# A change to a kernel

A Trainium2 kernel in Tile for eight cores. Each change is traced through the code before it is run; then its result is given, and at the end why.

## The inputs

From the reference program:

~~~python
D_MODEL = 1024
BATCH = 1
SEQ = 512
DEPTH = 1
PLE_DIM = 256
EPS = 1e-6
GLA_HEADS = 4
GLA_DK = D_MODEL // 2 // GLA_HEADS
GLA_DV = D_MODEL // GLA_HEADS
GLA_RANK = 16
GLA_TAU = 16.0
GLA_CHUNK = 64
GLA_QK_W = GLA_HEADS * GLA_DK
GLA_V_W = GLA_HEADS * GLA_DV
ATT_GROUPS = ((128, 1), (512, 4), (2048, 16))
ATT_HEADS_PER_GROUP = 4
ATT_HEAD_DIM = 128
N_ATT_GROUPS = len(ATT_GROUPS)
N_ATT_HEADS = N_ATT_GROUPS * ATT_HEADS_PER_GROUP
ATT_W = ATT_HEADS_PER_GROUP * ATT_HEAD_DIM
ATT_BLOCK = 128
REL_BUCKETS = 32
REL_MAX_DIST = 2048
D_FF = 4 * D_MODEL
NEG_INF = -1e30
SPLIT_SIZES = (GLA_QK_W, GLA_QK_W, GLA_V_W, GLA_V_W, GLA_RANK,
               N_ATT_GROUPS * 3 * ATT_W, 2 * D_MODEL)
IN_COLS = sum(SPLIT_SIZES)
kernel_name = "hybrid_gla_dilated_attn_gated_block"
_drawn_inputs = setup_float32
def setup_float32(seed: int = 0) -> dict:
    key = jax.random.key(0)
    ks = jax.random.split(key, 20)
    def nrm(k, shape, scale):
        return jax.random.normal(k, shape, jnp.float32) * scale
    return {
        "x": nrm(ks[0], (BATCH, SEQ, D_MODEL), 1.0),
        "p": nrm(ks[1], (DEPTH, BATCH, SEQ, PLE_DIM), 1.0),
        "ln1": 1.0 + nrm(ks[2], (DEPTH, D_MODEL), 0.02),
        "w_in": nrm(ks[3], (DEPTH, D_MODEL, IN_COLS), D_MODEL ** -0.5),
        "w_a2": nrm(ks[4], (DEPTH, GLA_RANK, GLA_QK_W), GLA_RANK ** -0.5),
        "b_a": nrm(ks[5], (DEPTH, GLA_QK_W), 0.1),
        "gla_gn": 1.0 + nrm(ks[6], (DEPTH, GLA_V_W), 0.02),
        "w_o_gla": nrm(ks[7], (DEPTH, GLA_V_W, D_MODEL), GLA_V_W ** -0.5),
        "w_o_attn": nrm(ks[8], (DEPTH, ATT_W, D_MODEL), ATT_W ** -0.5),
        "w_out": nrm(ks[9], (DEPTH, D_MODEL, D_MODEL), D_MODEL ** -0.5),
        "ln2": 1.0 + nrm(ks[10], (DEPTH, D_MODEL), 0.02),
        "w_mlp1": nrm(ks[11], (DEPTH, D_MODEL, D_FF), D_MODEL ** -0.5),
        "w_mlp2": nrm(ks[12], (DEPTH, D_FF, D_MODEL), D_FF ** -0.5),
        "ln3": 1.0 + nrm(ks[13], (DEPTH, D_MODEL), 0.02),
        "w_pp": nrm(ks[14], (DEPTH, PLE_DIM, D_MODEL), PLE_DIM ** -0.5),
        "w_pg": nrm(ks[15], (DEPTH, D_MODEL, D_MODEL), D_MODEL ** -0.5),
        "rel_bias": nrm(ks[16], (REL_BUCKETS, N_ATT_HEADS), 0.5),
        "ln_f": 1.0 + nrm(ks[17], (D_MODEL,), 0.02),
    }
def setup_float32(seed=0):
    import zlib
    import numpy as np
    out = dict(_drawn_inputs(seed))
    spreads = {}
    factors = {'ln1': 4.029,
     'b_a': 3.896,
     'gla_gn': 8.0,
     'ln2': 12.282,
     'ln3': 200.0,
     'ln_f': 23.689,
     'rel_bias': 2.988,
     'p': 8.0,
     'w_pp': 8.0,
     'w_pg': 8.0}
    for name, (base, spread) in spreads.items():
        noise = np.random.default_rng([zlib.crc32(name.encode()), seed]).standard_normal(out[name].shape)
        drawn = base * np.exp(spread * noise) if base else spread * noise
        out[name] = __import__('jax').numpy.asarray(drawn.astype(out[name].dtype))
    for name, factor in factors.items():
        out[name] = (out[name] * factor).astype(out[name].dtype)
    return out
def setup_inputs():
    return {k: jnp.asarray(v).astype(jnp.bfloat16) for k, v in setup_float32(0).items()}
~~~

## The kernel

This version passes the check below. Parts that the changes do not touch are left out, as marked.

~~~python
from contextlib import ExitStack
import numpy as np
import ml_dtypes
from concourse import mybir, bass
BF = mybir.dt.bfloat16
F32 = mybir.dt.float32
AF = mybir.ActivationFunctionType
ALU = mybir.AluOpType
AX = mybir.AxisListType
EPS = 1e-6
NEG = -1e30
GROUPS = [list(range(8))]
def input_shard_spec():
    c = ("core_a", "core_b", "hbm")
    return {"w_mlp1": (None, None, c), "w_mlp2": (None, c, None)}
def _bucket(n):
    max_exact = 16
    nf = np.maximum(n, 1).astype(np.float32)
    large = max_exact + (np.log(nf / max_exact) / np.log(2048 / max_exact) * 16).astype(np.int32)
    large = np.minimum(large, 31)
    return np.where(n < max_exact, n, large).astype(np.int32)
def _bf(a):
    return np.asarray(a, dtype=np.float32).astype(ml_dtypes.bfloat16)
def _onehot_table():
    oh = np.zeros((33, 3, 384), np.float32)
    m = np.arange(384)
    delta = 255 - m
    for g in range(3):
        if g == 0:
            ok = (delta >= 0) & (delta <= 128)
            dist = np.maximum(delta, 0)
        elif g == 1:
            ok = (delta >= 0) & (delta <= 128)
            dist = np.maximum(delta, 0) * 4
        else:
            ok = (delta >= 0) & (delta <= 127) & (delta % 4 == 0)
            dist = np.maximum(delta, 0) * 4
        b = _bucket(dist)
        for i in range(384):
            if ok[i]:
                oh[b[i], g, i] = 1.0
            else:
                oh[32, g, i] = NEG
    return oh.reshape(33, 3 * 384)
def _perms():
    pm = np.zeros((128, 5, 128), np.float32)
    for r in range(4):
        for mcol in range(128):
            i = mcol % 32
            pm[127 - (4 * i + r), r, mcol] = 1.0
    for mcol in range(128):
        pm[127 - mcol, 4, mcol] = 1.0
    return pm.reshape(128, 640)
def kernel(tc, ins, outs):
    nc = tc.nc
    pid = nc.partition_id()
    h = pid % 4
    c_id = nc.inline_tensor(_bf(np.eye(128, dtype=np.float32)))
    c_pm = nc.inline_tensor(_bf(_perms()))
    c_oh = nc.inline_tensor(_bf(_onehot_table()))
    cm = np.zeros((128, 64), np.float32)
    for a in range(128):
        cm[a, (a % 64):] = 1.0
    c_mask = nc.inline_tensor(_bf(cm))
    ET = mybir.EngineType
    ENGS = {ET.SP, ET.Pool, ET.PE, ET.DVE, ET.Activation}
    with tc.sbuf_pool(name="sb", bufs=1) as sb, tc.sbuf_pool(name="wk", bufs=2) as wk, \
            tc.psum_pool(name="ps", bufs=8) as psp, tc.manual_schedule(engines=ENGS):
        def bank(dt=F32, shape=(128, 512)):
            return psp.tile(list(shape), dt, name="bank", tag="bank")
        class Acc:
            def __init__(self):
                self.first = None
            def mm(self, out, lhsT, rhs, stop=True, **kw):
                i = nc.tensor.matmul(out, lhsT, rhs, start=self.first is None, stop=stop, skip_group_check=True, **kw)
                if self.first is None:
                    self.first = i
                return i
        pre_pool = ExitStack()
        pp = pre_pool.enter_context(tc.sbuf_pool(name="pre", bufs=1))
        xt = [pp.tile([128, 1024], BF, name=f"xt{T}") for T in range(4)]
        ident = sb.tile([128, 128], BF, name="ident")
        lnv = sb.tile([24, 128], BF, name="lnv")
        oh = pp.tile([33, 1152], BF, name="oh")
        tab = pp.tile([33, 12], BF, name="tab")
        nc.vector.memset(tab[:], 1.0)
        def load_x(T):
            nc.sync.dma_start(out=xt[T][:], in_=ins["x"][0, 128 * T:128 * T + 128, :])
        def load_ln(i, src):
            nc.sync.dma_start(out=lnv[8 * i:8 * i + 8, :], in_=src.rearrange("(k p) -> k p", p=128))
        load_x(0)
        nc.sync.dma_start(out=ident[:], in_=c_id[:])
        load_ln(0, ins["ln1"][0])
        load_x(1)
        load_x(2)
        load_x(3)
        onesb = sb.tile([128, 128], BF, name="onesb")
        nc.vector.memset(onesb[:], 1.0)
        zz = sb.tile([128, 512], BF, name="zz")
        nc.vector.memset(zz[:], 0.0)
        eps = sb.tile([128, 1], F32, name="eps")
        nc.vector.memset(eps[:], EPS)
        ones32 = sb.tile([128, 128], F32, name="ones32")
        nc.vector.memset(ones32[:], 1.0)
        mhalf = sb.tile([128, 4], F32, name="mhalf")
        nc.vector.memset(mhalf[:], -0.5)
        sendO = sb.tile([128, 8, 2, 64], BF, name="sendO")
        sendG = sb.tile([128, 8, 4, 64], BF, name="sendG")
        def warm(n, width=512):
            wb = bank()
            for _ in range(n):
                nc.tensor.matmul(wb[:, 0:width], zz[:, 0:128], zz[:, 0:width], start=True, stop=True)
        nc.scalar.preload_act_table_set("natural_log_exp_and_others")
        tc.mark_branch_hint_location("arms", hint=pid // 4, engines=[ET.PE])
        warm(6)
        ss = sb.tile([128, 4], F32, name="ss")
        rs = sb.tile([128, 4], F32, name="rs")
        hT = pp.tile([128, 8, 512], BF, name="hT")
        identf = sb.tile([128, 128], F32, name="identf")
        lnT = sb.tile([128, 24], F32, name="lnT")
        def square(T, eng):
            junk = pp.tile([128, 1024], BF, name="junk", bufs=2)
            if eng == 0:
                return nc.scalar.activation(out=junk[:], in_=xt[T][:], func=AF.Square, accum_out=ss[:, T:T + 1])
            else:
                return nc.vector.scalar_tensor_tensor(out=junk[:], in0=xt[T][:], scalar=1.0, in1=xt[T][:],
                                               op0=ALU.mult, op1=ALU.mult, accum_out=ss[:, T:T + 1])
        def half(hb):
            pts = [bank(BF, (128, 4, 256)), bank(BF, (128, 4, 256))]
            for Tl in range(2):
                T = 2 * hb + Tl
                for k in range(8):
                    nc.tensor.transpose(pts[k // 4][:, k % 4, 128 * Tl:128 * Tl + 128], xt[T][:, 128 * k:128 * k + 128], ident[:])
            nc.vector.tensor_tensor(out=hT[:, 0:4, 256 * hb:256 * hb + 256], in0=pts[0][:],
                                    in1=lnT[:, 0:4].unsqueeze(2).broadcast_to([128, 4, 256]), op=ALU.mult)
            for k in range(4):
                ev = nc.scalar.activation(out=hT[:, 4 + k, 256 * hb:256 * hb + 256], in_=pts[1][:, k], func=AF.Copy,
                                          scale=lnT[:, 4 + k:5 + k])
            return ev
        negr = sb.tile([1, 128], BF, name="negr")
        nc.vector.memset(negr[:], NEG)
        ind0 = sb.tile([1, 128], BF, name="ind0")
        nc.vector.memset(ind0[:], 0.0)
        nc.vector.memset(ind0[:, 0:32], 1.0)
        rsb = pp.tile([128, 512], F32, name="rsb")
        def diagonals(vals, name):
            vh = wk.tile([128, 4], BF, name=name + "h", tag="vh", bufs=2)
            nc.vector.tensor_copy(out=vh[:], in_=vals[:])
            vl = wk.tile([128, 4], F32, name=name + "l", tag="vl", bufs=2)
            nc.vector.tensor_tensor(out=vl[:], in0=vals[:], in1=vh[:], op=ALU.subtract)
            dgs = []
            for part in (vals, vl):
                dg = wk.tile([128, 4, 128], BF, name=name, tag="dg", bufs=4)
                for T in range(4):
                    if part is vl and T < 2:
                        nc.scalar.activation(out=dg[:, T], in_=ident[:], func=AF.Copy, scale=vl[:, T:T + 1])
                    else:
                        nc.vector.tensor_scalar(out=dg[:, T], in0=ident[:], scalar1=part[:, T:T + 1], scalar2=None, op0=ALU.mult)
                dgs.append(dg)
            return dgs
        def spread_mm(dgs):
            bc = bank(F32, (128, 4, 128))
            for i, dg in enumerate(dgs):
                nc.tensor.matmul(bc[:], onesb[:], dg[:], start=i == 0, stop=i == 1)
            return bc
        def spread(vals, name):
            return spread_mm(diagonals(vals, name))
        def prefix():
            lnp = bank(BF, (128, 32))
            nc.tensor.transpose(lnp[:, 0:8], lnv[0:8, :], ident[0:8, 0:8])
            nc.vector.tensor_copy(out=lnT[:, 0:8], in_=lnp[:, 0:8])
            square(0, 0)
            square(1, 1)
            half(0)
            half(1)
            warm(5)
        def statistics(rest=True):
            square(2, 0)
            if rest:
                square(3, 1)
            nc.scalar.activation(out=rs[:], in_=ss[:], func=AF.Ln, scale=1.0 / 1024, bias=eps[:])
            nc.scalar.activation(out=rs[:], in_=rs[:], func=AF.Exp, scale=-0.5)
        nc.gpsimd.tensor_copy(out=identf[:], in_=ident[:])
        def spread_rs():
            bc = spread(rs, "dgr")
            nc.vector.tensor_copy(out=rsb[:], in_=bc[:].rearrange("p a b -> p (a b)"))
        wi = ins["w_in"][0].rearrange("(k p) n -> p k n", p=128)
        def proj_d(w, c0, width=128):
            ps = bank()
            for k in range(8):
                nc.tensor.matmul(ps[0:width, :], w[:, k, c0:c0 + width], hT[:, k, :], start=k == 0, stop=k == 7)
            return ps
        def wtile(name, shape):
            return sb.tile(shape, BF, name=name)
        def load(t, src, a0, a1, step=2):
            for a in range(a0, a1, step):
                nc.sync.dma_start(out=t[:, a:a + step], in_=src[:, a:a + step])
        def rows(nm):
            return ins[nm][0].rearrange("(k p) n -> p k n", p=128)
# ... lines 200 to 202 left out
        xo = sb.tile([64, 1024], BF, name="xo")
        po = sb.tile([64, 256], BF, name="po")
        def late_loads():
            nc.sync.dma_start(out=xo[:], in_=ins["x"][0][bass.ds(pid * 64, 64), :])
            nc.sync.dma_start(out=po[:], in_=ins["p"][0, 0][bass.ds(pid * 64, 64), :])
            load_ln(1, ins["ln2"][0])
            load_ln(2, ins["ln3"][0])
            load(wpp, rows("w_pp"), 0, 2)
            load(woa, rows("w_o_attn"), 0, 4)
            load(wog, rows("w_o_gla"), 0, 8)
            load(wout, rows("w_out"), 0, 6)
        def later_loads():
            load(wout, rows("w_out"), 6, 8)
            load(w1, rows("w_mlp1"), 0, 8, 4)
        prefix()
        recvG = sb.tile([128, 8, 4, 64], BF, name="recvG")
        recvO = sb.tile([128, 8, 2, 64], BF, name="recvO")
        pieces = [(0, 2), (2, 5), (5, 8)]
        sendX = [sb.tile([128, b - a, 64], BF, name=f"sendX{a}") for a, b in pieces]
        recvX = [sb.tile([128, 8, b - a, 64], BF, name=f"recvX{a}") for a, b in pieces]
# ... lines 223 to 225 left out
        with tc.If(pid >= 4, preferred_fallthrough_block=True, label="arms") as cmp:
            with tc.sbuf_pool(name="att", bufs=1) as ab:
                nc.sync.dma_start(out=tab[0:32, :], in_=ins["rel_bias"][:, :])
                nc.sync.dma_start(out=oh[:], in_=c_oh[:])
                hold = ab.tile([1, 8], F32, name="hold")
                nc.vector.memset(hold[:], 0.0)
                gps = []
                grow = ab.tile([12, 1152], BF, name="grow")
                scr = nc.dram_tensor("scr", [12, 1152], BF)
                sap = scr[:]
                wp = {}
                R = ab.tile([128, 512], BF, name="R")
                pm = ab.tile([128, 640], BF, name="pm")
                wv12 = ab.tile([128, 8, 2, 128], BF, name="wv12")
                order = [(0, 0), (0, 1), (1, 0), (1, 1), (2, 0), (2, 1), (0, 2), (1, 2), (2, 2)]
                def load_w(n0, n1):
                    for g, j in order[n0:n1]:
# ... lines 243 to 245 left out
                        else:
                            t = ab.tile([128, 8, 128], BF, name=f"w{g}{j}")
# ... lines 248 to 275 left out
                def qk(g, j):
                    ps = proj_d(wp[g, j], 0)
                    return ps
                def qk_out(g, j, ps):
                    t = ab.tile([128, 512], BF, name=f"p{g}{j}")
                    if j == 0:
                        nc.vector.scalar_tensor_tensor(out=t[:], in0=ps[:], scalar=128 ** -0.5, in1=rsb[:], op0=ALU.mult, op1=ALU.mult)
                        qT[g] = t
                    else:
                        nc.vector.tensor_tensor(out=t[:], in0=ps[:], in1=rsb[:], op=ALU.mult)
                        kT[g] = t
                statistics(False)
# ... lines 288 to 297 left out
                rsr = ab.tile([128, 4], F32, name="rsr")
                nc.vector.tensor_copy(out=rsr[:], in_=rsrp[:])
                PT = ab.tile([128, 4, 4, 128], BF, name="PT")
                negm = ab.tile([128, 4], F32, name="negm")
                Z = ab.tile([128, 4], F32, name="Z")
                Ps = []
                def scores(r):
                    S = bank()
# ... lines 306 to 319 left out
                    P = ab.tile([128, 512], BF, name="P", tag="P", bufs=4)
                    nc.scalar.activation(out=P[:], in_=S[:], func=AF.Exp, bias=negm[:, r:r + 1], accum_out=Z[:, r:r + 1])
                    Ps.append(P)
                def ptrans(r):
                    ptp = bank(BF, (128, 4, 128))
                    for c in range(4):
                        nc.tensor.transpose(ptp[:, c], Ps[r][:, 128 * c:128 * c + 128], ident[:])
                    if r % 2 == 0:
                        nc.vector.tensor_copy(out=PT[:, :, r, :], in_=ptp[:])
                    else:
                        nc.scalar.copy(out=PT[:, :, r, :], in_=ptp[:])
                V0 = ab.tile([128, 4, 128], BF, name="V0")
                V12 = ab.tile([128, 4, 2, 128], BF, name="V12")
# ... lines 333 to 344 left out
                rz = ab.tile([128, 4], F32, name="rz")
                rzb = ab.tile([128, 4, 128], F32, name="rzb")
# ... lines 347 to 381 left out
        with cmp.Else():
            with tc.sbuf_pool(name="gla", bufs=1) as ab:
                wq = ab.tile([128, 8, 128], BF, name="wq")
                nc.sync.dma_start(out=wq[:], in_=wi[:, :, bass.ds(h * 128, 128)])
                wa = ab.tile([128, 8, 32], BF, name="wa")
                nc.gpsimd.memset(wa[:], 0.0)
                nc.sync.dma_start(out=wa[:, :, 0:16], in_=wi[:, :, 3072:3088])
                wa2 = ab.tile([128, 128], BF, name="wa2")
# ... lines 390 to 392 left out
                wk_ = ab.tile([128, 8, 128], BF, name="wkk")
                nc.sync.dma_start(out=wk_[:], in_=wi[:, :, bass.ds(h * 128 + 512, 128)])
                ba = ab.tile([128, 1], BF, name="ba")
                nc.gpsimd.dma_start(out=ba[:], in_=ins["b_a"][0][bass.ds(h * 128, 128)].unsqueeze(1))
                cmask = ab.tile([128, 64], BF, name="cmask")
                nc.sync.dma_start(out=cmask[:], in_=c_mask[:])
                wv = ab.tile([128, 8, 256], BF, name="wv")
                nc.sync.dma_start(out=wv[:], in_=wi[:, :, bass.ds(h * 256 + 1024, 256)])
                wr = ab.tile([128, 8, 256], BF, name="wr")
                nc.sync.dma_start(out=wr[:], in_=wi[:, :, bass.ds(h * 256 + 2048, 256)])
                gn = ab.tile([128, 2], BF, name="gn")
                nc.gpsimd.dma_start(out=gn[:], in_=ins["gla_gn"][0][bass.ds(h * 256, 256)].rearrange("(s p) -> p s", p=128))
                wg = []
                for i in range(2):
                    t = ab.tile([128, 8, 256], BF, name=f"wg{i}")
# ... lines 408 to 410 left out
                baf = ab.tile([128, 1], F32, name="baf")
                nc.gpsimd.tensor_copy(out=baf[:], in_=ba[:])
                gnh = ab.tile([128, 2], F32, name="gnh")
                nc.gpsimd.tensor_scalar(out=gnh[:], in0=gn[:], scalar1=0.5, scalar2=1.0, op0=ALU.mult, op1=ALU.mult)
                seg = ab.tile([128, 512], F32, name="seg")
                nc.gpsimd.memset(seg[:], 1.0)
                nc.gpsimd.memset(seg[:, ::64], 0.0)
                ATs = ab.tile([128, 4, 128], BF, name="ATs")
                nc.gpsimd.memset(ATs[:], 0.0)
                koP = ab.tile([128, 2, 4, 128], BF, name="koP")
# ... lines 421 to 428 left out
                haT = ab.tile([128, 512], BF, name="haT")
                nc.vector.tensor_tensor(out=haT[:], in0=psa[:], in1=rsb[:], op=ALU.mult)
                psk = proj_d(wk_, 0)
                qn = ab.tile([128, 512], F32, name="qn")
# ... lines 433 to 435 left out
                v = ab.tile([128, 4, 256], BF, name="v")
                vps = []
                for T2 in range(2):
                    ps = bank(F32, (128, 2, 256))
                    acc = Acc()
                    for j in range(2):
                        T = 2 * T2 + j
                        for k in range(8):
                            acc.mm(ps[:, j], hT[:, k, 128 * T:128 * T + 128], wv[:, k, :], stop=k == 7)
                    vps.append(ps)
                def v_out(T):
                    nc.scalar.activation(out=v[:, T], in_=vps[T // 2][:, T % 2], func=AF.Copy, scale=rs[:, T:T + 1])
                t1 = ab.tile([128, 512], F32, name="t1")
                nc.scalar.activation(out=t1[:], in_=zp[:], func=AF.Abs, bias=baf[:])
                mn = ab.tile([128, 512], F32, name="mn")
# ... lines 451 to 454 left out
                B = ab.tile([128, 512], F32, name="B")
                nc.vector.tensor_tensor_scan(B[:], seg[:], mn[:], 0.0, ALU.mult, ALU.add)
                kn = ab.tile([128, 512], F32, name="kn")
                nc.vector.tensor_tensor(out=kn[:], in0=psk[:], in1=rsb[:], op=ALU.mult)
                Bv = B[:].rearrange("p (n c) -> p n c", c=64)
                eb = ab.tile([128, 512], F32, name="eb")
                nc.scalar.activation(out=eb[:], in_=B[:], func=AF.Exp, scale=1.0 / 16)
                enb = ab.tile([128, 512], F32, name="enb")
# ... lines 463 to 465 left out
                eo = ab.tile([128, 512], F32, name="eo")
# ... lines 467 to 472 left out
                qd = ab.tile([128, 512], BF, name="qd")
                nc.vector.tensor_tensor(out=qd[:], in0=qn[:], in1=eb[:], op=ALU.mult)
                kin = ab.tile([128, 512], BF, name="kin")
                nc.vector.tensor_tensor(out=kin[:], in0=kn[:], in1=enb[:], op=ALU.mult)
                kou = ab.tile([128, 512], BF, name="kou")
                nc.vector.tensor_tensor(out=kou[:], in0=kn[:], in1=eo[:], op=ALU.mult)
                def gate_mm(i, ps=None, k0=0, k1=8):
                    ps = ps or bank()
                    for k in range(k0, k1):
                        nc.tensor.matmul(ps[:], wg[i // 2][:, k, 128 * (i % 2):128 * (i % 2) + 128], hT[:, k, :], start=k == 0, stop=k == 7)
                    return ps
                def gate_scaled(ps):
                    gt = ab.tile([128, 512], F32, name="gt", bufs=2)
                    nc.vector.tensor_tensor(out=gt[:], in0=ps[:], in1=rsb[:], op=ALU.mult)
                    return gt
                def gate_tanh(i, gt):
                    nc.scalar.activation(out=sendG[:, :, i, :], in_=gt[:].rearrange("p (r t) -> p r t", t=64), func=AF.Tanh, scale=0.5)
                def gate_out(i, ps):
                    gate_tanh(i, gate_scaled(ps))
                rr, th = [], []
                for s in range(2):
                    ps = proj_d(wr, 128 * s)
                    t = ab.tile([128, 512], F32, name=f"rr{s}")
                    nc.vector.tensor_tensor(out=t[:], in0=ps[:], in1=rsb[:], op=ALU.mult)
                    rr.append(t)
                    t = ab.tile([128, 512], F32, name=f"th{s}")
                    nc.scalar.activation(out=t[:], in_=rr[s][:], func=AF.Tanh, scale=0.5)
                    th.append(t)
                AT = bank(F32, (128, 4, 64))
# ... lines 502 to 504 left out
                    accs[pr].mm(AT[64 * pr:64 * pr + 64, T], kin[:, 64 * n:64 * n + 64], qd[:, 64 * n:64 * n + 64])
                kop = bank(BF, (128, 4, 128))
                for T in range(4):
                    nc.tensor.transpose(kop[:, T], kou[:, 128 * T:128 * T + 128], ident[:])
                g0 = gate_mm(0, None, 0, 4)
                for pr in range(2):
                    q0 = 64 * pr
                    nc.vector.tensor_copy(out=koP[q0:q0 + 64, pr], in_=kop[q0:q0 + 64])
                for pr in range(2):
                    q0 = 64 * pr
                    nc.vector.tensor_tensor(out=ATs[q0:q0 + 64, :, q0:q0 + 64], in0=AT[q0:q0 + 64],
                                            in1=cmask[q0:q0 + 64].unsqueeze(1).broadcast_to([64, 4, 64]), op=ALU.mult)
                ups = []
                for T in range(4):
                    up2 = bank(F32, (128, 2, 256))
                    acc = Acc()
                    for pr in range(2):
                        if 2 * T + pr < 7:
                            acc.mm(up2[:, pr], koP[:, pr, T], v[:, T])
                            ups.append(up2[:, pr])
                gate_mm(0, g0, 4, 8)
                Sf = None
                Sb = []
                for n in range(7):
                    s_new = ab.tile([128, 256], F32, name=f"S{n}")
                    if n == 0:
                        nc.vector.tensor_copy(out=s_new[:], in_=ups[n])
                    else:
                        nc.vector.scalar_tensor_tensor(out=s_new[:], in0=Sf[:], scalar=ebv[:, n, 63:64], in1=ups[n],
                                                       op0=ALU.mult, op1=ALU.add)
                    Sf = s_new
                    s_b = ab.tile([128, 256], BF, name=f"Sb{n}")
                    nc.gpsimd.tensor_copy(out=s_b[:], in_=s_new[:])
                    Sb.append(s_b)
                gate_out(0, g0)
                sg = []
                for s in range(2):
                    t = ab.tile([128, 512], F32, name=f"sg{s}")
                    nc.vector.scalar_tensor_tensor(out=t[:], in0=th[s][:], scalar=1.0, in1=rr[s][:], op0=ALU.add, op1=ALU.mult)
                    sg.append(t)
                g1 = gate_mm(1)
                gt1 = gate_scaled(g1)
                oT = [bank(), bank()]
                accs = [Acc(), Acc()]
                for T in range(4):
                    for s in range(2):
                        accs[s].mm(oT[s][:, 128 * T:128 * T + 128], v[:, T, 128 * s:128 * s + 128], ATs[:, T])
                for n in range(1, 8):
                    for s in range(2):
                        accs[s].mm(oT[s][:, 64 * n:64 * n + 64], Sb[n - 1][:, 128 * s:128 * s + 128],
                                   qd[:, 64 * n:64 * n + 64])
                sq = []
                for s in range(2):
                    t = ab.tile([128, 512], BF, name=f"sq{s}")
                    nc.scalar.activation(out=t[:], in_=oT[s][:], func=AF.Square)
                    sq.append(t)
                gate_tanh(1, gt1)
                g2 = gate_mm(2, None, 0, 6)
                sqp = bank(F32, (128, 4))
                acc = Acc()
                for T in range(4):
                    for s in range(2):
                        acc.mm(sqp[:, T:T + 1], sq[s][:, 128 * T:128 * T + 128], onesb[:, 0:1], stop=s == 1)
                gate_mm(2, g2, 6, 8)
                ro = ab.tile([128, 4], F32, name="ro")
                nc.vector.tensor_scalar(out=ro[:], in0=sqp[:], scalar1=1.0 / 256, scalar2=EPS, op0=ALU.mult, op1=ALU.add)
                nc.gpsimd.tensor_tensor(out=ro[:], in0=ro[:], in1=mhalf[:], op=ALU.pow)
                o1 = [ab.tile([128, 512], F32, name=f"o1{s}") for s in range(2)]
                nc.vector.scalar_tensor_tensor(out=o1[0][:], in0=oT[0][:], scalar=gnh[:, 0:1], in1=sg[0][:], op0=ALU.mult, op1=ALU.mult)
                og = ab.tile([128, 512], F32, name="og")
                nc.scalar.activation(out=og[:], in_=oT[1][:], func=AF.Copy, scale=gnh[:, 1:2])
                nc.gpsimd.tensor_tensor(out=o1[1][:], in0=og[:], in1=sg[1][:], op=ALU.mult)
                gt2 = gate_scaled(g2)
                dgo = diagonals(ro, "dgo")
                gate_tanh(2, gt2)
                g3 = gate_mm(3)
                bc = spread_mm(dgo)
                warm(4)
                gate_out(3, g3)
                for s in range(2):
                    nc.vector.tensor_tensor(out=sendO[:, :, s, :], in0=o1[s][:].rearrange("p (r t) -> p r t", t=64),
                                            in1=bc[:].rearrange("p a b -> p (a b)").rearrange("p (r t) -> p r t", t=64), op=ALU.mult)
        pre_pool.close()
        with tc.sbuf_pool(name="late", bufs=1, reuse_waits="tile") as lt:
            n0 = cc.remote_dma_broadcast_einops(recvO[:], sendO[:], remote_sem=cc.sems[0], rearrange="R p S s t -> S p R s t")
            n1 = cc.remote_dma_broadcast_einops(recvG[:], sendG[:], remote_sem=cc.sems[1], rearrange="R p S s t -> S p R s t")
            nc.vector.tensor_copy(out=wout[0:1, 6, 0:1], in_=sendO[0:1, 0, 0, 0:1])
            later_loads()
            lnp2 = bank(BF, (128, 24))
            nc.tensor.transpose(lnp2[:], lnv[:], ident[0:24, 0:24])
            nc.vector.tensor_copy(out=lnT[:, 8:24], in_=lnp2[:, 8:24])
            ln2h = sb.tile([128, 8], F32, name="ln2h")
            nc.gpsimd.tensor_scalar(out=ln2h[:], in0=lnT[:, 8:16], scalar1=0.5, scalar2=1.0, op0=ALU.mult, op1=ALU.mult)
            xop = bank(BF, (128, 8, 64))
            for k in range(8):
                nc.tensor.transpose(xop[:, k], xo[:, 128 * k:128 * k + 128], ident[0:64, 0:64])
            xoT = lt.tile([128, 8, 64], BF, name="xoT")
            nc.vector.tensor_scalar(out=xoT[:], in0=xop[:], scalar1=2.0, scalar2=None, op0=ALU.mult)
            pairm = lt.tile([128, 2, 64], F32, name="pairm")
            for j in range(2):
                nc.gpsimd.tensor_tensor(out=pairm[:, j], in0=identf[:, 0:64], in1=identf[:, 64:128], op=ALU.add)
            pop = bank(BF, (128, 2, 64))
            for k in range(2):
                nc.tensor.transpose(pop[:, k], po[:, 128 * k:128 * k + 128], ident[0:64, 0:64])
            warm(1)
            poT = lt.tile([128, 2, 64], BF, name="poT")
            nc.vector.tensor_copy(out=poT[:], in_=pop[:])
            ppp = bank()
            acc = [Acc(), Acc()]
            for k in range(2):
                for hf in range(2):
                    acc[hf].mm(ppp[64 * hf:64 * hf + 64, :], poT[:, k], wpp[:, k, 512 * hf:512 * hf + 512], stop=k == 1)
            pph = lt.tile([128, 512], F32, name="pph")
            nc.scalar.mul(out=pph[:], in_=ppp[:], mul=0.5)
            cc.wait_inc(cc.sems[0], n0, acquire=[recvO[:]])
            cc.wait_inc(cc.sems[1], n1, acquire=[recvG[:]])
            ygs, yas = [bank(F32, (128, 4, 64)) for _ in range(2)], [bank(F32, (128, 4, 64)) for _ in range(2)]
            mixT = lt.tile([128, 8, 64], BF, name="mixT")
            rGv = recvG[:].rearrange("p r s t -> p (r s) t")
            for q in range(2):
                yg, ya = ygs[q], yas[q]
                accg, acca = Acc(), Acc()
                for m in range(4 * q, 4 * q + 4):
                    for k in range(4):
                        acca.mm(ya[:, m - 4 * q], woa[:, k, 128 * m:128 * m + 128], recvO[:, 4 + k, 0], stop=k == 3)
                for m in range(4 * q, 4 * q + 4):
                    for k in range(8):
                        accg.mm(yg[:, m - 4 * q], wog[:, k, 128 * m:128 * m + 128], recvO[:, k // 2, k % 2], stop=k == 7)
                sl = slice(4 * q, 4 * q + 4)
                tb = lt.tile([128, 4, 64], F32, name="tb", bufs=2)
                nc.vector.scalar_tensor_tensor(out=tb[:], in0=rGv[:, 8 + 4 * q:12 + 4 * q], scalar=1.0, in1=ya[:], op0=ALU.add, op1=ALU.mult)
                ta = lt.tile([128, 4, 64], F32, name="ta", bufs=2)
                nc.vector.scalar_tensor_tensor(out=ta[:], in0=rGv[:, 4 * q:4 * q + 4], scalar=1.0, in1=yg[:], op0=ALU.add, op1=ALU.mult)
                nc.vector.tensor_tensor(out=mixT[:, sl], in0=ta[:], in1=tb[:], op=ALU.add)
            x1p = [bank(F32, (128, b - a, 64)) for a, b in pieces]
            x1tp = bank()
            accx = [Acc() for _ in pieces]
            acct = [Acc(), Acc()]
            x1t = lt.tile([128, 512], F32, name="x1t")
            x1h = lt.tile([128, 8, 64], BF, name="x1h")
            x1l = lt.tile([128, 8, 64], BF, name="x1l")
            junk2 = lt.tile([128, 512], BF, name="junk2")
            ss1 = lt.tile([128, 1], F32, name="ss1")
            r2 = lt.tile([128, 1], F32, name="r2")
            ni = []
            for c, (a, b) in enumerate(pieces):
                accx[c].mm(x1p[c][:], ident[:], xoT[:, a:b], stop=False)
            for kh in range(2):
                for c, (a, b) in enumerate(pieces):
                    for m in range(a, b):
                        for k in range(4 * kh, 4 * kh + 4):
                            accx[c].mm(x1p[c][:, m - a], wout[:, k, 128 * m:128 * m + 128], mixT[:, k], stop=k == 7)
                    if kh == 1:
                        nc.vector.tensor_tensor(out=sendX[c][:], in0=x1p[c][:],
                                                in1=ln2h[:, a:b].unsqueeze(2).broadcast_to([128, b - a, 64]), op=ALU.mult)
                        ni.append(cc.remote_dma_broadcast_einops(recvX[c][:], sendX[c][:], remote_sem=cc.sems[2 + c], repeat="R p k t -> S p R k t"))
            for c, (a, b) in enumerate(pieces):
                nc.scalar.activation(out=x1h[:, a:b], in_=x1p[c][:], func=AF.Copy, scale=0.5)
            for c, (a, b) in enumerate(pieces):
                nc.vector.scalar_tensor_tensor(out=x1l[:, a:b], in0=x1p[c][:], scalar=0.5, in1=x1h[:, a:b], op0=ALU.mult, op1=ALU.subtract)
            for c in range(len(pieces)):
                cc.wait_inc(cc.sems[2 + c], ni[c], acquire=[recvX[c][:]])
            exchange.close()
            def fold3(k0, k1):
                for k in range(k0, k1):
                    nc.vector.tensor_scalar(out=wpg[:, k], in0=wpg[:, k], scalar1=lnT[:, 16 + k:17 + k], scalar2=None, op0=ALU.mult)
            wpg = lt.tile([128, 8, 1024], BF, name="wpg")
            lnF = lt.tile([128, 512], BF, name="lnF")
            nc.vector.tensor_copy(out=w2[0:1, 0, 0:1], in_=recvX[2][0:1, 0, 0, 0:1])
            load(w2, rows("w_mlp2"), 0, 4)
            load(wpg, rows("w_pg"), 0, 8)
            for hf in range(2):
                nc.sync.dma_start(out=lnF[64 * hf:64 * hf + 64, :],
                                  in_=ins["ln_f"][512 * hf:512 * hf + 512].unsqueeze(0).broadcast_to([64, 512]))
            pairs = pairm[:].rearrange("p a b -> p (a b)")
            aT = lt.tile([128, 4, 512], BF, name="aT")
            zb = [bank() for _ in range(4)]
            def turn(part, last):
                for m in range(4):
                    for hf in range(2):
                        acct[hf].mm(x1tp[64 * hf:64 * hf + 64, 128 * m:128 * m + 128], part[:, 4 * hf + m], ident[:], stop=last)
            turn(x1h, False)
            for c, (a, b) in enumerate(pieces):
                if c == 1:
                    turn(x1l, True)
                    nc.scalar.copy(out=x1t[:], in_=x1tp[:])
                    nc.scalar.activation(out=junk2[:], in_=x1t[:], func=AF.Square, accum_out=ss1[:])
                if c == 2:
                    sp2 = bank(F32, (128, 1))
                    nc.tensor.matmul(sp2[:], pairs, ss1[:], start=True, stop=True)
                    nc.vector.tensor_scalar(out=r2[:], in0=sp2[:], scalar1=1.0 / 1024, scalar2=EPS, op0=ALU.mult, op1=ALU.add)
                    nc.vector.reciprocal(r2[:], r2[:])
                for f in range(4):
                    for k in range(a, b):
                        nc.tensor.matmul(zb[f][:].rearrange("p (r t) -> p r t", t=64), w1[:, k, 128 * f:128 * f + 128],
                                         recvX[c][:, :, k - a, :], start=k == 0, stop=k == 7)
            for f in range(4):
                rl = lt.tile([128, 512], F32, name="rl", bufs=2)
                nc.scalar.activation(out=rl[:], in_=zb[f][:], func=AF.Relu)
                nc.vector.scalar_tensor_tensor(out=aT[:, f], in0=zb[f][:], scalar=0.0, in1=rl[:], op0=ALU.max, op1=ALU.mult)
            nc.scalar.preload_act_table_set("exp_and_others")
            fold3(0, 5)
            chunks = [(0, 256), (256, 384), (384, 512)]
            sendM = [lt.tile([128, 8, b - a], BF, name=f"sendM{a}") for a, b in chunks]
            recvM = [lt.tile([128, 8, b - a], BF, name=f"recvM{a}") for a, b in chunks]
            fin = [lt.tile([128, 8, 256], BF, name=f"fin{q}") for q in range(2)]
            exchange = ExitStack()
            cc = exchange.enter_context(tc.collective(replica_groups=GROUPS, sems=len(chunks) + 2,
                                                      shared_outs=[t[:] for t in recvM + fin]))
            ni = []
            for c, (a, b) in enumerate(chunks):
                W = b - a
                nb = 512 // W
                mp = [bank(F32, (128, nb, W)) for _ in range(8 // nb)]
                accm = [[Acc(), Acc()] for _ in mp]
                seq = [(f, S) for f in range(4) for S in range(8)] if c == 0 else [(f, S) for S in range(8) for f in range(4)]
                for f, S in seq:
                    for hf in range(2):
                        accm[S // nb][hf].mm(mp[S // nb][64 * hf:64 * hf + 64, S % nb], aT[:, f, 64 * S:64 * S + 64],
                                             w2[:, f, 512 * hf + a:512 * hf + b], stop=f == 3)
                for i, t in enumerate(mp):
                    if c == 2 and i == 1:
                        nc.scalar.copy(out=sendM[c][:, 4:6, :], in_=t[:, 0:2])
                        nc.vector.tensor_copy(out=sendM[c][:, 6:8, :], in_=t[:, 2:4])
                    elif i % 2 == 0:
                        nc.scalar.copy(out=sendM[c][:, nb * i:nb * i + nb, :], in_=t[:])
                    else:
                        nc.vector.tensor_copy(out=sendM[c][:, nb * i:nb * i + nb, :], in_=t[:])
                if c == 0:
                    fold3(5, 8)
                ni.append(cc.remote_dma_broadcast_einops(recvM[c][:], sendM[c][:], remote_sem=cc.sems[c], rearrange="R p S c -> S p R c"))
            for c in range(len(chunks)):
                cc.wait_inc(cc.sems[c], ni[c], acquire=[recvM[c][:]])
            x2b = lt.tile([128, 512], BF, name="x2b")
            x2 = lt.tile([128, 512], F32, name="x2")
            x2T = lt.tile([128, 4, 128], BF, name="x2T")
            ss3 = lt.tile([128, 4], F32, name="ss3")
            U = bank()
            accu = [Acc(), Acc()]
            sp3 = bank(F32, (128, 1))
            sms = {}
            def total(j):
                sms[j] = bank(F32, (128, 128))
                c = 0 if j < 2 else j - 1
                a = 128 * j - chunks[c][0]
                for R_ in range(8):
                    nc.tensor.matmul(sms[j][:], ident[:], recvM[c][:, R_, a:a + 128], start=R_ == 0, stop=R_ == 7)
            def cols(j):
                return slice(128 * j, 128 * j + 128)
            def residual(j):
                nc.vector.scalar_tensor_tensor(out=x2b[:, cols(j)], in0=sms[j][:], scalar=r2[:], in1=x1t[:, cols(j)], op0=ALU.mult, op1=ALU.add)
                nc.scalar.activation(out=junk2[:, cols(j)], in_=x2b[:, cols(j)], func=AF.Square, accum_out=ss3[:, j:j + 1])
            def features(j):
                tp = bank(BF, (128, 128))
                nc.tensor.transpose(tp[:], x2b[:, cols(j)], ident[:])
                nc.vector.tensor_copy(out=x2T[:, j], in_=tp[:])
            def residual_f32(j):
                nc.vector.scalar_tensor_tensor(out=x2[:, cols(j)], in0=sms[j][:], scalar=r2[:], in1=x1t[:, cols(j)], op0=ALU.mult, op1=ALU.add)
            def gate_cols(j):
                for up in range(2):
                    k = 4 * up + j
                    for hf in range(2):
                        accu[hf].mm(U[64 * hf:64 * hf + 64, :], x2T[:, j, 64 * up:64 * up + 64],
                                    wpg[:, k, 512 * hf:512 * hf + 512], stop=k == 7)
            total(0)
            residual(0)
            total(1)
            residual(1)
            total(2)
            features(0)
            residual(2)
            features(1)
            gate_cols(0)
            features(2)
            nc.gpsimd.tensor_tensor(out=ss3[:, 0:1], in0=ss3[:, 0:1], in1=ss3[:, 1:2], op=ALU.add)
            nc.gpsimd.tensor_tensor(out=ss3[:, 0:1], in0=ss3[:, 0:1], in1=ss3[:, 2:3], op=ALU.add)
            nc.tensor.matmul(sp3[:], pairs, ss3[:, 0:1], start=True, stop=False, skip_group_check=True)
            total(3)
            residual(3)
            gate_cols(1)
            features(3)
            nc.tensor.matmul(sp3[:], pairs, ss3[:, 3:4], start=False, stop=True, skip_group_check=True)
            gate_cols(2)
            gate_cols(3)
            warm(9)
            r3h = lt.tile([128, 1], F32, name="r3h")
            nc.vector.tensor_scalar(out=r3h[:], in0=sp3[:], scalar1=4.0 / 1024, scalar2=4.0 * EPS, op0=ALU.mult, op1=ALU.add)
            nc.gpsimd.tensor_tensor(out=r3h[:], in0=r3h[:], in1=mhalf[:, 0:1], op=ALU.pow)
            for j in range(4):
                residual_f32(j)
            x3 = lt.tile([128, 512], F32, name="x3")
            x3l = lt.tile([128, 512], F32, name="x3l")
            ss4 = lt.tile([128, 2], F32, name="ss4")
            sp4 = bank(F32, (128, 1))
            th = lt.tile([128, 512], F32, name="thf")
            gp = lt.tile([128, 512], F32, name="gpf")
            for q in range(2):
                sl = slice(256 * q, 256 * q + 256)
                nc.scalar.activation(out=th[:, sl], in_=U[:, sl], func=AF.Tanh, scale=r3h[:])
            halves = [slice(0, 256), slice(256, 512)]
            for sl in halves:
                nc.vector.scalar_tensor_tensor(out=gp[:, sl], in0=th[:, sl], scalar=1.0, in1=pph[:, sl], op0=ALU.add, op1=ALU.mult)
            for q, sl in enumerate(halves):
                nc.vector.tensor_tensor(out=x3[:, sl], in0=gp[:, sl], in1=x2[:, sl], op=ALU.add)
                nc.scalar.activation(out=junk2[:, sl], in_=x3[:, sl], func=AF.Square, accum_out=ss4[:, q:q + 1])
                nc.tensor.matmul(sp4[:], pairs, ss4[:, q:q + 1], start=q == 0, stop=q == 1)
            for q, sl in enumerate(halves):
                (nc.gpsimd if q == 0 else nc.vector).tensor_tensor(out=x3l[:, sl], in0=x3[:, sl], in1=lnF[:, sl], op=ALU.mult)
            rf = lt.tile([128, 1], F32, name="rf")
            nc.vector.tensor_scalar(out=rf[:], in0=sp4[:], scalar1=1.0 / 1024, scalar2=EPS, op0=ALU.mult, op1=ALU.add)
            nc.gpsimd.tensor_tensor(out=rf[:], in0=rf[:], in1=mhalf[:, 0:1], op=ALU.pow)
            sendF = [lt.tile([128, 256], BF, name=f"sendF{q}") for q in range(2)]
            nc.vector.tensor_scalar(out=sendF[0][:], in0=x3l[:, 0:256], scalar1=rf[:], scalar2=None, op0=ALU.mult)
            nc.scalar.activation(out=sendF[1][:], in_=x3l[:, 256:512], func=AF.Copy, scale=rf[:])
            ni = []
            for q in range(2):
                ni.append(cc.remote_dma_broadcast_einops(fin[q][:], sendF[q][:], remote_sem=cc.sems[len(chunks) + q], repeat="R p c -> S p R c"))
            for q in range(2):
                cc.wait_inc(cc.sems[len(chunks) + q], ni[q], acquire=[fin[q][:]])
            exchange.close()
            for q in range(2):
                for hf in range(2):
                    c0 = 512 * hf + 256 * q
                    (nc.sync if hf == 0 else nc.scalar).dma_start(out=outs[0][0][:, c0:c0 + 256].rearrange("(r t) c -> t r c", t=64),
                                                                  in_=fin[q][64 * hf:64 * hf + 64])
~~~

## The check

Each version is built for the chip and then run in the instruction-level simulator with its race detector on. The run must end, and the outputs must be finite and agree with the reference within bounds. A version can fail by a data race, a semaphore race, a deadlock, NaN or inf, wrong values, a read of memory that it has not written, or a refusal by the build. The simulator fills memory that was never written with NaN and refuses most reads of bytes that still belong to an earlier tile. Tile gives a tile its slot at its first write; tiles of one tag take their slots in the order in which the code first writes them, while other ready work may be reordered; a deadlock over slots is found when the kernel is built.

## Change 1, to the kernel above

~~~diff
--- before.py
+++ after.py
@@ -4,6 +4,7 @@
 from concourse import mybir, bass
 BF = mybir.dt.bfloat16
 F32 = mybir.dt.float32
+F32R = mybir.dt.float32r
 AF = mybir.ActivationFunctionType
 ALU = mybir.AluOpType
 AX = mybir.AxisListType
@@ -600,7 +601,7 @@
                 nc.tensor.transpose(xop[:, k], xo[:, 128 * k:128 * k + 128], ident[0:64, 0:64])
             xoT = lt.tile([128, 8, 64], BF, name="xoT")
             nc.vector.tensor_scalar(out=xoT[:], in0=xop[:], scalar1=2.0, scalar2=None, op0=ALU.mult)
-            pairm = lt.tile([128, 2, 64], F32, name="pairm")
+            pairm = lt.tile([128, 2, 64], F32R, name="pairm")
             for j in range(2):
                 nc.gpsimd.tensor_tensor(out=pairm[:, j], in0=identf[:, 0:64], in1=identf[:, 64:128], op=ALU.add)
             pop = bank(BF, (128, 2, 64))
@@ -644,7 +645,7 @@
             x1h = lt.tile([128, 8, 64], BF, name="x1h")
             x1l = lt.tile([128, 8, 64], BF, name="x1l")
             junk2 = lt.tile([128, 512], BF, name="junk2")
-            ss1 = lt.tile([128, 1], F32, name="ss1")
+            ss1 = lt.tile([128, 1], F32R, name="ss1")
             r2 = lt.tile([128, 1], F32, name="r2")
             ni = []
             for c, (a, b) in enumerate(pieces):
@@ -738,7 +739,7 @@
             x2b = lt.tile([128, 512], BF, name="x2b")
             x2 = lt.tile([128, 512], F32, name="x2")
             x2T = lt.tile([128, 4, 128], BF, name="x2T")
-            ss3 = lt.tile([128, 4], F32, name="ss3")
+            ss3 = lt.tile([128, 4], F32R, name="ss3")
             U = bank()
             accu = [Acc(), Acc()]
             sp3 = bank(F32, (128, 1))
@@ -794,7 +795,7 @@
                 residual_f32(j)
             x3 = lt.tile([128, 512], F32, name="x3")
             x3l = lt.tile([128, 512], F32, name="x3l")
-            ss4 = lt.tile([128, 2], F32, name="ss4")
+            ss4 = lt.tile([128, 2], F32R, name="ss4")
             sp4 = bank(F32, (128, 1))
             th = lt.tile([128, 512], F32, name="thf")
             gp = lt.tile([128, 512], F32, name="gpf")
~~~

### Trace

1. The hunks in order:
 - The name `F32R = mybir.dt.float32r` is added at module level.
 - `pairm` [128, 2, 64] turns from F32 to F32R, and so does its view `pairs` [128, 128].
 - `ss1` [128, 1] turns to F32R.
 - `ss3` [128, 4] turns to F32R.
 - `ss4` [128, 2] turns to F32R.
 
 No semaphore, tag, bank, index or instruction is added. The destinations `sp2`, `sp3` and `sp4` stay F32 banks of one column.

2. Name and space. `F32R` is bound before `kernel` runs, and every use is `lt.tile(..., F32R, ...)`. A float32r source is read as float32, so an element keeps four bytes: `pairm` stays 512 bytes per partition, `ss1` 4, `ss3` 16 and `ss4` 8. No slot moves.

3. `pairm`. The writer is `nc.gpsimd.tensor_tensor(out=pairm[:, j], in0=identf[:, 0:64], in1=identf[:, 64:128], op=ALU.add)` for j = 0 and 1, covering all 128 columns. GpSimd touches only SBUF. The values are 0 or 1, since row a has its one at column a or a - 64. Any reduced mantissa holds them exactly. Both operands of each matmul change type: `pairs` with `ss1`, with `ss3[:, 0:1]`, with `ss3[:, 3:4]`, and with `ss4[:, q:q + 1]`. No F32 operand is left facing an F32R one.

4. Writers before reads.
 - `ss1` is written by the Square with `accum_out=ss1[:]` at c == 1 and read at c == 2.
 - `ss3` columns 0, 1 and 2 are written by `residual(0..2)`. Two GpSimd adds fold them into column 0, and the first `sp3` matmul follows. Column 3 is written by `residual(3)` before the second.
 - `ss4[:, 0:1]` and `ss4[:, 1:2]` are each written just before their matmul.
 
 The tile history orders these as before, and no unwritten column is read.

5. Does a rounding of the sums break the values? Each sum is of squares over 512 columns or a part, and all terms are positive. With a rounding on the order of bf16x-style splits or finer, the relative error of a total is small, and the -0.5 power halves it. `r2` uses a reciprocal and carries the full relative error, but it only scales the MLP branch, whose operands are already BF. Wrong values are not the likely result.

6. PSUM groups. `sp3` opens with `start=True, stop=False` and closes with `start=False, stop=True` in its own bank. `sp4` uses q == 0 to start and q == 1 to stop. `first_mm` clears the bank's bits and the second matmul accumulates. The dtype of the inputs does not alter that, and the output remains fp32, which is TensorE's form on trn2 for a matmul, transposes apart.

7. Accumulator outputs. Three sites now give ScalarE an F32R `accum_out`: `ss1[:]`, `ss3[:, j:j + 1]` and `ss4[:, q:q + 1]`. The engine adds fp32 results into its accumulator. Is an F32R destination accepted by a precision check that looks for float32? The printed code has no accumulator output of this type, and the Trainium skill does not say. Similarly `ss3` is now both input and output of a GpSimd add. This stays open.

8. Shape of the float32r matmul. The moving operands are `ss1[:]`, `ss3[:, 0:1]`, `ss3[:, 3:4]` and `ss4[:, q:q + 1]`, every one of them with N = 1. The output is `bank(F32, (128, 1))`, also one column. For plain fp32 this one-column form is in the passing kernel. float32r is a different path through the array: the skill's PSUM page groups float32r matmuls with fp8 DoubleRow as ones that force the full column group, so such instructions do carry constraints of their own. A path that handles fp32 elements in a faster form may well want an even count of moving and output columns, and here the count is odd at all five matmuls. The Trainium skill does not state such a rule, so this is a suspicion that no line closes.

9. The forced column group itself is harmless here: M = 128 fills all four quadrants, and no other group shares those banks.

10. Weighing. Ordering, space, initialization and accuracy all close. What remains is legality at build time: the one-column float32r matmul first, and the F32R accumulator outputs second. Either would be met at construction, before any run. The forecast leans to a refusal by the build, with substantial doubt because the governing rule is not stated; if the build accepts both, the version should pass.

Verdict before the run: the build refuses it (chance of passing: 35 in 100).

### Result

The version was refused by the build.

~~~text
ValueError: Not accumulating in float32! This might be a precision bug. Fix or silence `with nc.allow_low_precision(reason=...):`
~~~

## Trying a fix

Step 7 found it: "Not accumulating in float32!" fits the three F32R `accum_out` targets, `ss1[:]`, `ss3[:, j:j + 1]` and `ss4[:, q:q + 1]`. Repair can restore float32 accumulators and hand every float32r matmul a separately written F32R operand.

~~~diff
--- before.py
+++ after.py
@@ -646,5 +646,6 @@
             x1l = lt.tile([128, 8, 64], BF, name="x1l")
             junk2 = lt.tile([128, 512], BF, name="junk2")
-            ss1 = lt.tile([128, 1], F32R, name="ss1")
+            ss1 = lt.tile([128, 1], F32, name="ss1")
+            ss1r = lt.tile([128, 1], F32R, name="ss1r")
             r2 = lt.tile([128, 1], F32, name="r2")
             ni = []
@@ -693,5 +694,6 @@
                 if c == 2:
                     sp2 = bank(F32, (128, 1))
-                    nc.tensor.matmul(sp2[:], pairs, ss1[:], start=True, stop=True)
+                    nc.vector.tensor_copy(out=ss1r[:], in_=ss1[:])
+                    nc.tensor.matmul(sp2[:], pairs, ss1r[:], start=True, stop=True)
                     nc.vector.tensor_scalar(out=r2[:], in0=sp2[:], scalar1=1.0 / 1024, scalar2=EPS, op0=ALU.mult, op1=ALU.add)
                     nc.vector.reciprocal(r2[:], r2[:])
@@ -740,5 +742,6 @@
             x2 = lt.tile([128, 512], F32, name="x2")
             x2T = lt.tile([128, 4, 128], BF, name="x2T")
-            ss3 = lt.tile([128, 4], F32R, name="ss3")
+            ss3 = lt.tile([128, 4], F32, name="ss3")
+            ss3r = lt.tile([128, 2], F32R, name="ss3r")
             U = bank()
             accu = [Acc(), Acc()]
@@ -779,11 +782,12 @@
             features(2)
             nc.gpsimd.tensor_tensor(out=ss3[:, 0:1], in0=ss3[:, 0:1], in1=ss3[:, 1:2], op=ALU.add)
-            nc.gpsimd.tensor_tensor(out=ss3[:, 0:1], in0=ss3[:, 0:1], in1=ss3[:, 2:3], op=ALU.add)
-            nc.tensor.matmul(sp3[:], pairs, ss3[:, 0:1], start=True, stop=False, skip_group_check=True)
+            nc.gpsimd.tensor_tensor(out=ss3r[:, 0:1], in0=ss3[:, 0:1], in1=ss3[:, 2:3], op=ALU.add)
+            nc.tensor.matmul(sp3[:], pairs, ss3r[:, 0:1], start=True, stop=False, skip_group_check=True)
             total(3)
             residual(3)
             gate_cols(1)
             features(3)
-            nc.tensor.matmul(sp3[:], pairs, ss3[:, 3:4], start=False, stop=True, skip_group_check=True)
+            nc.vector.tensor_copy(out=ss3r[:, 1:2], in_=ss3[:, 3:4])
+            nc.tensor.matmul(sp3[:], pairs, ss3r[:, 1:2], start=False, stop=True, skip_group_check=True)
             gate_cols(2)
             gate_cols(3)
@@ -796,5 +800,6 @@
             x3 = lt.tile([128, 512], F32, name="x3")
             x3l = lt.tile([128, 512], F32, name="x3l")
-            ss4 = lt.tile([128, 2], F32R, name="ss4")
+            ss4 = lt.tile([128, 2], F32, name="ss4")
+            ss4r = lt.tile([128, 2], F32R, name="ss4r")
             sp4 = bank(F32, (128, 1))
             th = lt.tile([128, 512], F32, name="thf")
@@ -809,5 +814,6 @@
                 nc.vector.tensor_tensor(out=x3[:, sl], in0=gp[:, sl], in1=x2[:, sl], op=ALU.add)
                 nc.scalar.activation(out=junk2[:, sl], in_=x3[:, sl], func=AF.Square, accum_out=ss4[:, q:q + 1])
-                nc.tensor.matmul(sp4[:], pairs, ss4[:, q:q + 1], start=q == 0, stop=q == 1)
+                nc.vector.tensor_copy(out=ss4r[:, q:q + 1], in_=ss4[:, q:q + 1])
+                nc.tensor.matmul(sp4[:], pairs, ss4r[:, q:q + 1], start=q == 0, stop=q == 1)
             for q, sl in enumerate(halves):
                 (nc.gpsimd if q == 0 else nc.vector).tensor_tensor(out=x3l[:, sl], in0=x3[:, sl], in1=lnF[:, sl], op=ALU.mult)
~~~

All three accumulator outputs are F32 again, and each matmul still reads F32R on both sides, with its column written just before. Three small tiles add 20 bytes of data per partition before padding. The larger risk is the one that step 8 raised: five one-column float32r matmuls remain, and a build rule on their width may have been hidden by the first refusal. Chance of passing: 42 in 100.

The patched version was refused by the build.

~~~text
(Matmult: I-1294)Source Kernel "test_kernel:timed_kernel"File "kernel.py",line 697 [INTERNAL_ERROR] [NCC_IXCG864] ISA check failed - Please open a support ticket at https:/issues/new. You may also be able to obtain more information using the 'XLA_IR_DEBUG' and 'XLA_HLO_DEBUG' environment variables.
~~~

### A second try, on top of the first

The accumulator fault is gone; a second one that it hid now shows. The message, "ISA check failed", gives code NCC_IXCG864 and kernel.py line 697, but no rule. Counting from the change's hunk at line 739, with the two lines the first try added above, line 697 is the `sp2` matmul, the first with `pairs` as F32R. Its dtypes agree and its 128 rows and columns are ordinary; what stands out is step 8's suspicion, N = 1 in `ss1r[:]` and `sp2[:]`. An even count on both sides is thus the likely requirement. The repair must give each float32r matmul two written, adjacent columns and two output columns. The four others, two into `sp3` and two into `sp4`, have the same width and are widened too; readers keep column 0.

~~~diff
--- before.py
+++ after.py
@@ -647,5 +647,5 @@
             junk2 = lt.tile([128, 512], BF, name="junk2")
             ss1 = lt.tile([128, 1], F32, name="ss1")
-            ss1r = lt.tile([128, 1], F32R, name="ss1r")
+            ss1r = lt.tile([128, 2], F32R, name="ss1r")
             r2 = lt.tile([128, 1], F32, name="r2")
             ni = []
@@ -693,8 +693,8 @@
                     nc.scalar.activation(out=junk2[:], in_=x1t[:], func=AF.Square, accum_out=ss1[:])
                 if c == 2:
-                    sp2 = bank(F32, (128, 1))
-                    nc.vector.tensor_copy(out=ss1r[:], in_=ss1[:])
+                    sp2 = bank(F32, (128, 2))
+                    nc.vector.tensor_copy(out=ss1r[:], in_=ss1[:].broadcast_to([128, 2]))
                     nc.tensor.matmul(sp2[:], pairs, ss1r[:], start=True, stop=True)
-                    nc.vector.tensor_scalar(out=r2[:], in0=sp2[:], scalar1=1.0 / 1024, scalar2=EPS, op0=ALU.mult, op1=ALU.add)
+                    nc.vector.tensor_scalar(out=r2[:], in0=sp2[:, 0:1], scalar1=1.0 / 1024, scalar2=EPS, op0=ALU.mult, op1=ALU.add)
                     nc.vector.reciprocal(r2[:], r2[:])
                 for f in range(4):
@@ -743,8 +743,8 @@
             x2T = lt.tile([128, 4, 128], BF, name="x2T")
             ss3 = lt.tile([128, 4], F32, name="ss3")
-            ss3r = lt.tile([128, 2], F32R, name="ss3r")
+            ss3r = lt.tile([128, 4], F32R, name="ss3r")
             U = bank()
             accu = [Acc(), Acc()]
-            sp3 = bank(F32, (128, 1))
+            sp3 = bank(F32, (128, 2))
             sms = {}
             def total(j):
@@ -782,17 +782,17 @@
             features(2)
             nc.gpsimd.tensor_tensor(out=ss3[:, 0:1], in0=ss3[:, 0:1], in1=ss3[:, 1:2], op=ALU.add)
-            nc.gpsimd.tensor_tensor(out=ss3r[:, 0:1], in0=ss3[:, 0:1], in1=ss3[:, 2:3], op=ALU.add)
-            nc.tensor.matmul(sp3[:], pairs, ss3r[:, 0:1], start=True, stop=False, skip_group_check=True)
+            nc.gpsimd.tensor_tensor(out=ss3r[:, 0:2], in0=ss3[:, 0:1].broadcast_to([128, 2]), in1=ss3[:, 2:3].broadcast_to([128, 2]), op=ALU.add)
+            nc.tensor.matmul(sp3[:], pairs, ss3r[:, 0:2], start=True, stop=False, skip_group_check=True)
             total(3)
             residual(3)
             gate_cols(1)
             features(3)
-            nc.vector.tensor_copy(out=ss3r[:, 1:2], in_=ss3[:, 3:4])
-            nc.tensor.matmul(sp3[:], pairs, ss3r[:, 1:2], start=False, stop=True, skip_group_check=True)
+            nc.vector.tensor_copy(out=ss3r[:, 2:4], in_=ss3[:, 3:4].broadcast_to([128, 2]))
+            nc.tensor.matmul(sp3[:], pairs, ss3r[:, 2:4], start=False, stop=True, skip_group_check=True)
             gate_cols(2)
             gate_cols(3)
             warm(9)
             r3h = lt.tile([128, 1], F32, name="r3h")
-            nc.vector.tensor_scalar(out=r3h[:], in0=sp3[:], scalar1=4.0 / 1024, scalar2=4.0 * EPS, op0=ALU.mult, op1=ALU.add)
+            nc.vector.tensor_scalar(out=r3h[:], in0=sp3[:, 0:1], scalar1=4.0 / 1024, scalar2=4.0 * EPS, op0=ALU.mult, op1=ALU.add)
             nc.gpsimd.tensor_tensor(out=r3h[:], in0=r3h[:], in1=mhalf[:, 0:1], op=ALU.pow)
             for j in range(4):
@@ -801,6 +801,6 @@
             x3l = lt.tile([128, 512], F32, name="x3l")
             ss4 = lt.tile([128, 2], F32, name="ss4")
-            ss4r = lt.tile([128, 2], F32R, name="ss4r")
-            sp4 = bank(F32, (128, 1))
+            ss4r = lt.tile([128, 4], F32R, name="ss4r")
+            sp4 = bank(F32, (128, 2))
             th = lt.tile([128, 512], F32, name="thf")
             gp = lt.tile([128, 512], F32, name="gpf")
@@ -814,10 +814,10 @@
                 nc.vector.tensor_tensor(out=x3[:, sl], in0=gp[:, sl], in1=x2[:, sl], op=ALU.add)
                 nc.scalar.activation(out=junk2[:, sl], in_=x3[:, sl], func=AF.Square, accum_out=ss4[:, q:q + 1])
-                nc.vector.tensor_copy(out=ss4r[:, q:q + 1], in_=ss4[:, q:q + 1])
-                nc.tensor.matmul(sp4[:], pairs, ss4r[:, q:q + 1], start=q == 0, stop=q == 1)
+                nc.vector.tensor_copy(out=ss4r[:, 2 * q:2 * q + 2], in_=ss4[:, q:q + 1].broadcast_to([128, 2]))
+                nc.tensor.matmul(sp4[:], pairs, ss4r[:, 2 * q:2 * q + 2], start=q == 0, stop=q == 1)
             for q, sl in enumerate(halves):
                 (nc.gpsimd if q == 0 else nc.vector).tensor_tensor(out=x3l[:, sl], in0=x3[:, sl], in1=lnF[:, sl], op=ALU.mult)
             rf = lt.tile([128, 1], F32, name="rf")
-            nc.vector.tensor_scalar(out=rf[:], in0=sp4[:], scalar1=1.0 / 1024, scalar2=EPS, op0=ALU.mult, op1=ALU.add)
+            nc.vector.tensor_scalar(out=rf[:], in0=sp4[:, 0:1], scalar1=1.0 / 1024, scalar2=EPS, op0=ALU.mult, op1=ALU.add)
             nc.gpsimd.tensor_tensor(out=rf[:], in0=rf[:], in1=mhalf[:, 0:1], op=ALU.pow)
             sendF = [lt.tile([128, 256], BF, name=f"sendF{q}") for q in range(2)]
~~~

Every float32r matmul now streams two adjacent columns, both holding the same sum, into two PSUM columns, so nothing unwritten is read and column 0 carries the former total. Bank count and accumulation flags are unchanged, and the three F32R tiles grow by 20 bytes per partition in all. The remaining risks are a different rule behind the unnamed ISA check and the form of the zero-step broadcasts. Passing is likely. Chance of passing: 83 in 100.

The patched version passed the check.

The pass confirms that float32 accumulators with separate float32r operands two columns wide build and hold the bounds; the patched version was not run on a chip. The patch cures the faults for the check. It gives up direct float32r accumulation, adds four DVE copies and doubles each operand column. The even count remains an inference: widths, zero-step reads and tile sizes changed together, and no hunk ran alone.

## Why change 1 failed

The builder's rule, known from the first message, is for these sites that a `nc.scalar.activation` whose `accum_out` is not float32 is refused, unless it is silenced with `nc.allow_low_precision(reason=...)`. The message names no instruction; the likely first offender is `nc.scalar.activation(out=junk2[:], in_=x1t[:], func=AF.Square, accum_out=ss1[:])`. Before the change the F32 tiles protected these lines, as `ss`, filled by `square`, still is.

The GpSimd add into the F32R `pairm` is not what that check caught: it stands unchanged in the version that got past it.

The second refusal is of a matmul and states no rule. Between it and the pass the operand and output widths of the float32r matmuls went from one column to two, and the operand tiles grew. The runs show that the two-column form is accepted here. They do not show that a one-column float32r matmul is refused everywhere. Before the change these matmuls read plain F32, whose one-column form builds.

On a chip. The build refuses this version, so no program exists and nothing reaches a chip.

The trace in hindsight. The forecast was right. Step 7 held the cause of the first refusal and left it open: "Is an F32R destination accepted by a precision check that looks for float32?" Step 10 ranked the one-column matmul above it, but the accumulators were refused first.

Step 8's "may well want an even count" agrees with the second refusal and the pass of the patched version, yet stays an inference, since no message states it.

The pass settles that a GpSimd write of a float32r tile builds, in `pairm` and `ss3r`, and that step 5's judgement of the values held for sums turned to float32r after a float32 accumulation. The deciding steps that hold are 3, 4 and 6. No step rested on left-out lines.

To carry over. When a change retypes tiles to float32r for a matmul, list every `nc.scalar.activation` whose `accum_out` writes them, since the builder refuses such an accumulation that is not in float32 unless the code silences that check. Keeping the accumulator F32 and writing the float32r operand from it satisfies the check; the message also offers `nc.allow_low_precision(reason=...)`. Then treat the matmul's own form, its column count included, as a separate question for the build.
